# A change to a kernel

A Trainium2 kernel in Tile. Each change is traced through the code before it is run; then its result is given, and at the end why.

## The inputs

From the reference program:

~~~python
D_MODEL = 2048
BATCH = 1
SEQ = 256
DEPTH = 2
W_CONV = D_MODEL // 2
HEAD_DIM = 64
N_Q_HEADS = (D_MODEL // 2) // HEAD_DIM
N_KV_HEADS = N_Q_HEADS // 4
GQA_GROUP = N_Q_HEADS // N_KV_HEADS
W_ATT = N_Q_HEADS * HEAD_DIM
W_KV = N_KV_HEADS * HEAD_DIM
W_MIX = W_CONV + W_ATT
IN_SPLITS = [W_CONV, W_CONV, W_CONV, W_ATT, W_KV, W_KV, W_ATT]
W_IN = sum(IN_SPLITS)
CONV_WIDTH = 31
CONV_PAD = CONV_WIDTH // 2
WINDOW = 128
BLK = 128
NUM_BUCKETS = 32
MAX_DISTANCE = 128
PLE_DIM = 256
EPS = 1e-6
NEG = -1e30
N_MIXERS = 2
BLOCK = 128
NEG_INF = -1e30
RMS_EPS = 1e-6
FOX_HEAD_DIM = 64
FOX_HEADS = D_MODEL // FOX_HEAD_DIM
FOX_WIDTH = FOX_HEADS * FOX_HEAD_DIM
FOX_IN = 4 * FOX_WIDTH + FOX_HEADS
SWA_HEAD_DIM = 64
SWA_Q_HEADS = D_MODEL // SWA_HEAD_DIM
SWA_KV_HEADS = SWA_Q_HEADS // 8
SWA_GROUP = SWA_Q_HEADS // SWA_KV_HEADS
SWA_WINDOW = 128
SWA_WIDTH = SWA_Q_HEADS * SWA_HEAD_DIM
SWA_KV_WIDTH = SWA_KV_HEADS * SWA_HEAD_DIM
ROPE_THETA = 500000.0
def setup_inputs(seed=0):
    out = dict(first_inputs(seed))
    for name, value in second_inputs(seed + 1).items():
        if name != "x":
            out[name + "_2"] = value
    return out
def setup_inputs(seed=0):
    import zlib
    import numpy as np
    out = dict(_drawn_inputs(seed))
    spreads = {}
    factors = {'norm_g': 5.873,
     'conv_b': 4.519,
     'cln_g': 7.49,
     'cln_b': 8.0,
     'sink': 8.0,
     'pe_g': 4.456,
     'norm_g_2': 6.484,
     'swa_sinks_2': 35.066,
     'final_g_2': 7.501}
    for name, (base, spread) in spreads.items():
        noise = np.random.default_rng([zlib.crc32(name.encode()), seed]).standard_normal(out[name].shape)
        drawn = base * np.exp(spread * noise) if base else spread * noise
        out[name] = __import__('jax').numpy.asarray(drawn.astype(out[name].dtype))
    for name, factor in factors.items():
        out[name] = (out[name] * factor).astype(out[name].dtype)
    return out
~~~

## The kernel

This version passes the check below. Parts that the changes do not touch are left out, as marked.

~~~python
from contextlib import ExitStack
import numpy as np
import concourse.bass as bass
import concourse.tile as tile
from concourse import mybir
from concourse._compat import with_exitstack
from concourse.masks import make_identity
F32 = mybir.dt.float32
F32R = mybir.dt.float32r
AF = mybir.ActivationFunctionType
ALU = mybir.AluOpType
PSUM = bass.MemoryType.PSUM
DRAM = bass.MemoryType.DRAM
P = 128
T = 256
D = 2048
KC = D // P
NP = KC // 2
EPS = 1e-6
NEG = -1e30
TAPS = 31
PAD = TAPS // 2
AW = T + 2 * PAD
ROPE_HALF = 8
ROPE_THETA = 500000.0
CONV_PER_TICK = 4
WAIT_P, WAIT_V = 4, 2
@with_exitstack
def block_kernel(ctx: ExitStack, tc: tile.TileContext, I, out):
    nc = tc.nc
    V, A, G, PE = nc.vector, nc.scalar, nc.gpsimd, nc.tensor
    def pool(name, bufs, **kw):
        return ctx.enter_context(tc.tile_pool(name=name, bufs=bufs, **kw))
    cp = pool("const", 1)
    hp = pool("state", 1)
# ... lines 36 to 41 left out
    def work(name, shape=(P, 2, T)):
        return ap_.tile(list(shape), F32, tag=name, bufs=3 if name == "t" else 2, name=name)
    def mm_bank():
        return pp.tile([P, 2, T], F32, tag="mm", bufs=2, name="mm")
    def s_bank():
        return pp.tile([P, 2, T], F32, tag="s", bufs=2, name="s")
    def pt_bank():
        return pp.tile([P, 2, T], F32, tag="pt", bufs=2, name="pt")
    def o_bank():
        return pp.tile([P, 2, T], F32, tag="o", bufs=1, name="o")
    def cv_bank():
        return pp.tile([P, 2, T], F32, tag="cv", bufs=1, name="cv")
    def op_pair():
        hi = opp.tile([P, 2, T], F32R, tag="oh", bufs=12, name="oh")
        lo = opp.tile([P, 2, T], F32R, tag="ol", bufs=12, name="ol")
        return hi, lo
    background = []
    def start(gen, delay=0):
        background.append([delay, gen])
    def tick():
        for item in list(background):
            item[0] -= 1
            while item[0] <= 0:
                try:
                    item[0] = next(item[1])
                except StopIteration:
                    background.remove(item)
                    break
    def drain(gens=None):
        while any(gens is None or item[1] in gens for item in background):
            tick()
    h = [hp.tile([P, 2, T], F32, tag=f"h{j}", name=f"h{j}") for j in range(NP)]
    vec = cp.tile([P, 8, KC], F32, name="vec")
    cvec = cp.tile([P, 3, 2, 8], F32, name="cvec")
    sinkb = cp.tile([P, 2, 16], F32, name="sinkb")
    ssinkb = cp.tile([P, 32], F32, name="ssinkb")
    nsinkb = cp.tile([P, 2, 16], F32, name="nsinkb")
    nssinkb = cp.tile([P, 32], F32, name="nssinkb")
    bf = cp.tile([32, 1], F32, name="bf")
    mask = cp.tile([P, T], F32, name="mask")
    rbx = cp.tile([33, 16], F32, name="rbx")
    selr = cp.tile([P, 32], F32, name="selr")
    sel = cp.tile([P, 32], F32R, name="sel")
    ident = cp.tile([P, P], F32, name="ident")
    ones = cp.tile([P, 2], F32, name="ones")
    onesq = cp.tile([P, P], F32, name="onesq")
    cwh = cp.tile([P, 2, 8, TAPS], F32, name="cwh")
    chalf = cp.tile([P, 3, 2, 8], F32, name="chalf")
    peh = cp.tile([P, 2, KC], F32, name="peh")
    fgn = cp.tile([P, KC], F32, name="fgn")
    bd = dp.tile([16, 512], F32, name="bd")
    bdr = dp.tile([16, P, 512], F32, name="bdr")
    def load_h(js):
        for j in js:
            nc.sync.dma_start(out=h[j], in_=I["x"][:, 2 * j:2 * j + 2, :])
    def load_consts():
        nc.sync.dma_start(out=cvec, in_=I["cvec"])
        cw = work("t", (P, 2, 8, TAPS))
        nc.sync.dma_start(out=cw, in_=I["convw"])
        V.tensor_scalar(out=cwh, in0=cw, scalar1=0.5, scalar2=None, op0=ALU.mult)
        V.tensor_scalar(out=chalf, in0=cvec, scalar1=0.5, scalar2=None, op0=ALU.mult)
    def load_more_consts():
        onehot = work("t", (33, 512))
        nc.sync.dma_start(out=onehot, in_=I["onehot"])
        nc.sync.dma_start(out=rbx[0:32, :], in_=I["rel_bias"])
# ... lines 107 to 111 left out
        V.tensor_scalar(out=nsinkb, in0=sinkb, scalar1=-1.0, scalar2=None, op0=ALU.mult)
        V.tensor_scalar(out=nssinkb, in0=ssinkb, scalar1=-1.0, scalar2=None, op0=ALU.mult)
        V.tensor_scalar(out=peh, in0=vec[:, 2:4, :], scalar1=0.5, scalar2=None, op0=ALU.mult)
        V.tensor_tensor(out=fgn, in0=vec[:, 4, :], in1=vec[:, 5, :], op=ALU.mult)
        V.tensor_copy(out=sel, in_=selr)
        yield 2
        ps = o_bank()
        PE.matmul(out=ps[0:16].rearrange("p a t -> p (a t)"), lhsT=rbx, rhs=onehot,
                  start=True, stop=True)
        brow = work("t", (16, 512))
        V.tensor_copy(out=brow, in_=ps[0:16].rearrange("p a t -> p (a t)"))
        nc.sync.dma_start(out=bd, in_=brow)
        for g in range(4):
            yield 5
            nc.sync.dma_start(out=bdr[4 * g:4 * g + 4].rearrange("h p t -> p h t"),
                              in_=bd[None, 4 * g:4 * g + 4, :].broadcast_to([P, 4, 512]))
    def load_bias(g2):
        b = ap_.tile([P, 2, 3 * P], F32, tag="bias", bufs=2, name="bias")
        base = bdr[2 * g2:2 * g2 + 2]
        src = bass.AP(tensor=base.tensor, offset=base.offset + 127,
                      ap=[[511, P], [512 * P, 2], [1, 3 * P]])
        nc.sync.dma_start(out=b, in_=src)
        return b
    count = [0]
    early = {}
    def load_unit(src):
        raw = wp.tile([P, 1024], F32, tag="wraw", bufs=4, name="wraw")
        nc.sync.dma_start(out=raw, in_=src)
        return raw
    def unit(src, pool_every, key=None):
        raw = early.pop(key) if key in early else load_unit(src)
        hi = wp.tile([P, 1024], F32R, tag="whi", bufs=3, name="whi")
        lo = wp.tile([P, 1024], F32R, tag="wlo", bufs=3, name="wlo")
        A.copy(out=hi, in_=raw)
        count[0] += 1
        eng = G if pool_every and count[0] % pool_every == 0 else V
        eng.tensor_tensor(out=lo, in0=raw, in1=hi.bitcast(F32), op=ALU.subtract)
        return hi, lo
    def gemm_half(ps, w, chunk, a, kh, op, pool_every, first, last):
        hi, lo = unit(w[chunk, kh], pool_every, key=(w.tensor.name, w.offset, chunk, kh))
        for k in range(8):
            c = kh * 8 + k
            xh, xl = op[c // 2][0][:, c % 2, :], op[c // 2][1][:, c % 2, :]
            PE.matmul(out=ps[:, a, :], lhsT=hi[:, k * P:(k + 1) * P], rhs=xh,
                      start=(first and k == 0), stop=False)
            PE.matmul(out=ps[:, a, :], lhsT=hi[:, k * P:(k + 1) * P], rhs=xl,
                      start=False, stop=False)
        for k in range(8):
            c = kh * 8 + k
            xh = op[c // 2][0][:, c % 2, :]
            PE.matmul(out=ps[:, a, :], lhsT=lo[:, k * P:(k + 1) * P], rhs=xh,
                      start=False, stop=(last and k == 7))
        tick()
    def gemm_pair(w, pair, op, pool_every, khs=(0, 1)):
        ps = mm_bank()
        for a in range(2):
            for n, kh in enumerate(khs):
                gemm_half(ps, w, 2 * pair + a, a, kh, op, pool_every, n == 0, n == 1)
        return ps
    def gemm_two_pairs(w, pairs, op, pool_every, khs=(0, 1), before_second=None):
        ps = [mm_bank(), mm_bank()]
        order = [(0, 0, 0), (1, 0, 0), (0, 0, 1), (0, 1, 0), (0, 1, 1), (1, 0, 1), (1, 1, 0),
                 (1, 1, 1)]
        for i, (b, a, n) in enumerate(order):
            if n == 1 and before_second is not None:
                before_second()
                before_second = None
            gemm_half(ps[b], w, 2 * pairs[b] + a, a, khs[n], op, pool_every, n == 0, n == 1)
            if i == 4:
                yield ps[0]
        yield ps[1]
    def gemm_all(w, op, pool_every, khs=(0, 1), before_second=None, n=NP):
        yield from gemm_two_pairs(w, (0, 1), op, pool_every, khs, before_second)
        for j in range(2, n):
            yield gemm_pair(w, j, op, pool_every, khs)
    def gemm_tok(w, op, pool_every, second):
        pss = [mm_bank()[:, 0, :], second()[:, 0, :]]
        for u in range(4):
            hi, lo = unit(w[u], pool_every)
            for k in range(4):
                c = 4 * u + k
                for t in range(2):
                    xh = op[c // 2][0][:, c % 2, t * P:(t + 1) * P]
                    xl = op[c // 2][1][:, c % 2, t * P:(t + 1) * P]
                    wh, wl = hi[:, k * T:(k + 1) * T], lo[:, k * T:(k + 1) * T]
                    PE.matmul(out=pss[t], lhsT=xh, rhs=wh, start=(c == 0), stop=False)
                    PE.matmul(out=pss[t], lhsT=xl, rhs=wh, start=False, stop=False)
                    PE.matmul(out=pss[t], lhsT=xh, rhs=wl, start=False, stop=(c == KC - 1))
            tick()
        return pss
    def bc2(t):
        return t[:, None, :].broadcast_to([P, 2, T])
    def times_R(ps, R):
        z = work("z")
        V.tensor_tensor(out=z, in0=ps, in1=bc2(R), op=ALU.mult)
        return z
    def split_into(hi, lo, src, scale=None):
        if scale is None:
            A.copy(out=hi, in_=src)
            V.tensor_tensor(out=lo, in0=src, in1=hi.bitcast(F32), op=ALU.subtract)
        else:
            A.activation(out=hi, in_=src, func=AF.Copy, scale=scale)
            V.scalar_tensor_tensor(out=lo, in0=src, scalar=scale, in1=hi.bitcast(F32),
                                   op0=ALU.mult, op1=ALU.subtract)
    def split(src, scale=None):
        hi, lo = op_pair()
        split_into(hi, lo, src, scale)
        return hi, lo
    def scaled_split(src, gcols, on_dve=False):
        hi, lo = op_pair()
        for a in range(2):
            g = gcols[:, a:a + 1]
# ... lines 224 to 232 left out
    class SumSq:
        def __init__(self, tag="acc"):
            self.tag, self.acc = tag, None
        def add(self, src, gcols=None):
            first = self.acc is None
            if first:
                self.acc = ap_.tile([P, 2, T], F32, tag=self.tag, bufs=1, name="acc")
                sq = self.acc
            else:
                sq = work("t")
            if gcols is None:
                A.activation(out=sq, in_=src, func=AF.Square)
            else:
                for a in range(2):
                    A.activation(out=sq[:, a, :], in_=src[:, a, :], func=AF.Square,
                                 scale=gcols[:, a:a + 1])
            if not first:
                V.tensor_tensor(out=self.acc, in0=self.acc, in1=sq, op=ALU.add)
        def fold(self):
            V.tensor_tensor(out=self.acc[:, 0, :], in0=self.acc[:, 0, :], in1=self.acc[:, 1, :],
                            op=ALU.add)
        def add_chunk(self, src):
            sq = work("t", (P, T))
            A.activation(out=sq, in_=src, func=AF.Square)
            V.tensor_tensor(out=self.acc[:, 0, :], in0=self.acc[:, 0, :], in1=sq, op=ALU.add)
        def token_sums(self):
            ps = o_bank()
            for t in range(2):
                PE.matmul(out=ps[:, 0, 2 * t:2 * t + 2], lhsT=self.acc[:, 0, t * P:(t + 1) * P],
                          rhs=ones, start=True, stop=True)
            return ps[:, 0, 0:4:2]
    def rsqrt_small(v, n):
        y = sp.tile([P, n], F32, tag="rs_y", bufs=4, name="rs_y")
        iv, iy = v.bitcast(mybir.dt.int32), y.bitcast(mybir.dt.int32)
        V.tensor_scalar(out=iy, in0=iv, scalar1=1, scalar2=None, op0=ALU.arith_shift_right)
        V.tensor_scalar(out=iy, in0=iy, scalar1=-1, scalar2=0x5F3759DF, op0=ALU.mult, op1=ALU.add)
        for _ in range(3):
            t1 = sp.tile([P, n], F32, tag="rs_t", bufs=4, name="rs_t")
            V.tensor_tensor(out=t1, in0=y, in1=y, op=ALU.mult)
            V.scalar_tensor_tensor(out=t1, in0=t1, scalar=-0.5, in1=v, op0=ALU.mult, op1=ALU.mult)
            y2 = sp.tile([P, n], F32, tag="rs_y", bufs=4, name="rs_y")
# ... lines 274 to 276 left out
    def mean_eps(ps, n, extra=None):
        v = sp.tile([P, 2], F32, tag="rs_v", bufs=2, name="rs_v")
        if extra is not None:
            u = sp.tile([P, 2], F32, tag="rs_u", bufs=2, name="rs_u")
            V.tensor_tensor(out=u, in0=ps, in1=extra, op=ALU.mult)
            ps = u
        V.tensor_scalar(out=v, in0=ps, scalar1=1.0 / n, scalar2=EPS, op0=ALU.mult, op1=ALU.add)
        return v
    def rows_psum(col):
        ps = o_bank()
        for t in range(2):
            PE.transpose(out=ps[:, 0, t * P:(t + 1) * P],
                         in_=col[:, t:t + 1].broadcast_to([P, P]), identity=ident)
        return ps[:, 0, :]
    def to_rows(col, R):
        A.copy(out=R, in_=rows_psum(col))
    def row_tile(name):
        return ap_.tile([P, T], F32, tag="R", bufs=4, name=name)
    def norm_gen(ss, n, box, wait=(1, 2)):
        ss.fold()
        yield wait[0]
        box[0] = rsqrt_small(mean_eps(ss.token_sums(), n), 2)
        yield wait[1]
        R = row_tile("R")
        to_rows(box[0], R)
        box[1] = R
    def silu2(ps, R, name):
        z = times_R(ps, R)
        t = work("t")
        A.activation(out=t, in_=z, func=AF.Tanh, scale=0.5)
        g = work(name)
        V.scalar_tensor_tensor(out=g, in0=t, scalar=1.0, in1=z, op0=ALU.add, op1=ALU.mult)
        return g
    vv = ap_.tile([P, 3584], F32R, tag="vv", name="vv")
    vg = vv[:, 0:2560].rearrange("p (k g s d) -> p k g s d", k=2, g=4, s=5)
    vf = vv.rearrange("p (b k c s d) -> p b k c s d", b=2, k=2, c=2, s=7)
    kdh = ap_.tile([P, 2, 4, T], F32R, tag="kdh", name="kdh")
    kdl = ap_.tile([P, 4, T], F32R, tag="kdl", name="kdl")
    def attend_gen(q, k_of, c, mask_of, keys, gate, dst, v_of,
                   sink=None, nsink=None, extra=None, norm_on_act=False):
        sc = [s_bank(), s_bank()]
        for qt in range(2):
            n = keys[qt]
            qs = slice(qt * P, (qt + 1) * P)
            for hh in range(2):
                PE.matmul(out=sc[hh][:, qt, 0:n], lhsT=q[:, 2 * c + hh, qs],
                          rhs=k_of(hh)[0][:, 0:n], start=True, stop=False)
            for hh in range(2):
                r = slice(64 * hh, 64 * hh + 64)
                PE.matmul(out=sc[hh][:, qt, 0:n], lhsT=q[r, 2 * c + hh, qs],
                          rhs=k_of(hh)[1][:, 0:n], start=False, stop=(extra is None))
            if extra is not None:
                for hh in range(2):
                    l, r = extra(hh)
                    PE.matmul(out=sc[hh][:, qt, 0:n], lhsT=l, rhs=r[:, 0:n], start=False, stop=True)
        pr = ap_.tile([P, 2, 2, T], F32, tag="pr", bufs=2, name="pr")
        mx = sp.tile([P, 2, 2], F32, tag="mx", bufs=2, name="mx")
# ... lines 334 to 339 left out
        negm = sp.tile([P, 2, 2], F32, tag="negm", bufs=2, name="negm")
# ... lines 341 to 346 left out
        sm = sp.tile([P, 2, 2], F32, tag="sm", bufs=2, name="sm")
# ... lines 348 to 352 left out
        if sink is not None:
            es = sp.tile([P, 2, 2], F32, tag="es", bufs=2, name="es")
# ... lines 355 to 358 left out
        rd = sp.tile([P, 2, 2], F32, tag="rd", bufs=2, name="rd")
        V.reciprocal(out=rd, in_=sm)
        for hh in range(2):
            for qt in range(2):
                p, r = pr[:, hh, qt, 0:keys[qt]], rd[:, hh, qt:qt + 1]
                if norm_on_act:
                    A.activation(out=p, in_=p, func=AF.Copy, scale=r)
                else:
                    V.tensor_scalar(out=p, in0=p, scalar1=r, scalar2=None, op0=ALU.mult)
        yield WAIT_P
        pth, ptl = [], []
        for hh in range(2):
            ps = pt_bank()
            for kt in range(2):
                for qt in range(2):
                    if kt * P >= keys[qt]:
                        continue
                    PE.transpose(out=ps[:, kt, qt * P:(qt + 1) * P],
                                 in_=pr[:, hh, qt, kt * P:(kt + 1) * P], identity=ident)
            ph = ap_.tile([P, 2, T], F32R, tag="pth", bufs=2, name="pth")
            pl = ap_.tile([P, 2, T], F32R, tag="ptl", bufs=2, name="ptl")
            psf, phf, plf = (x.rearrange("p a t -> p (a t)") for x in (ps, ph, pl))
            spans = [(0, 512)] if keys[0] == T else [(0, 256), (384, 512)]
            for a, b in spans:
                A.copy(out=phf[:, a:b], in_=psf[:, a:b])
                V.tensor_tensor(out=plf[:, a:b], in0=psf[:, a:b], in1=phf[:, a:b].bitcast(F32),
                                op=ALU.subtract)
            pth.append(ph)
            ptl.append(pl)
        yield WAIT_V
        late = gate[0] is None
        while gate[0] is None:
            yield 1
        if late and c:
            yield 1
        gate_c = gate[0][:, c, :]
        o = o_bank()
        for hh in range(2):
            for kt in range(2):
                q0 = 0 if kt * P < keys[0] else P
                vhl, v0 = v_of(hh, kt)
                PE.matmul(out=o[:, hh, q0:], lhsT=vhl, rhs=pth[hh][:, kt, q0:],
                          start=(kt == 0), stop=False)
                PE.matmul(out=o[:, hh, q0:], lhsT=v0, rhs=ptl[hh][:, kt, q0:], start=False,
                          stop=(kt == 1))
        y = ap_.tile([P, T], F32, tag="y", bufs=2, name="y")
        for hh in range(2):
            r = slice(64 * hh, 64 * hh + 64)
            A.copy(out=y[r], in_=o[64 - 64 * hh:128 - 64 * hh, hh, :])
            V.tensor_tensor(out=y[r], in0=o[r, hh, :], in1=y[r], op=ALU.add)
        V.tensor_tensor(out=y, in0=y, in1=gate_c, op=ALU.mult)
        split_into(dst[0][:, c, :], dst[1][:, c, :], y, 0.5)
    def q_stack(src):
        q = ap_.tile([P, 4, T], F32R, tag="q", bufs=2, name="q")
        for hh in range(2):
            r = slice(64 * hh, 64 * hh + 64)
            o = slice(64 - 64 * hh, 128 - 64 * hh)
            A.activation(out=q[r, hh::2, :], in_=src[r], func=AF.Copy, scale=0.125)
            V.scalar_tensor_tensor(out=q[o, hh::2, :], in0=src[r], scalar=0.125,
                                   in1=q[r, hh::2, :].bitcast(F32), op0=ALU.mult,
                                   op1=ALU.subtract)
        return q
    def zero_v():
        G.memset(vv.bitcast(F32), 0.0)
    def kdup(ks):
        hi, lo = kdh[:, 0], kdl
        for s in range(2):
            r = slice(64 * s, 64 * s + 64)
            o = slice(64 - 64 * s, 128 - 64 * s)
            A.copy(out=hi[r, s::2, :], in_=ks[r])
            V.tensor_tensor(out=lo[r, s::2, :], in0=ks[r], in1=hi[r, s::2, :].bitcast(F32),
                            op=ALU.subtract)
            A.copy(out=hi[o, s::2, :], in_=ks[r])
            V.tensor_copy(out=lo[o, s::2, :], in_=lo[r, s::2, :].bitcast(F32))
    def k_gqa(g):
        return lambda hh: (kdh[:, 0, g, :], kdl[64 * hh:64 * hh + 64, g, :])
    def v_gqa(pss, rcol):
        for t in range(2):
            src = pss[t].rearrange("p (g d) -> p g d", g=4)
            for s in (1, 3):
                A.activation(out=vg[:, t, :, s, :], in_=src, func=AF.Copy, scale=rcol[:, t:t + 1])
            V.scalar_tensor_tensor(out=vg[:, t, :, 2, :], in0=src, scalar=rcol[:, t:t + 1],
                                   in1=vg[:, t, :, 1, :].bitcast(F32), op0=ALU.mult,
                                   op1=ALU.subtract)
    def v_gqa_op(g):
        def v_of(hh, kt):
            v = vg[:, kt, g].rearrange("p s d -> p (s d)")
            return v[:, 64 + 64 * hh:192 + 64 * hh], v[:, 192 - 192 * hh:320 - 192 * hh]
        return v_of
    def v_pair_op(b, c):
        def v_of(hh, kt):
            v = vf[:, b, kt, c].rearrange("p s d -> p (s d)")
            return v[:, 320 * hh:320 * hh + P], v[:, P + 64 * hh:256 + 64 * hh]
        return v_of
    class Next:
        def __init__(self, gcols, second=None):
            self.op, self.ss, self.gcols = [], SumSq("acc"), gcols
            self.second = second
            self.ss2 = SumSq("acc2") if second is not None else None
        def operand(self, j, on_dve=False):
            self.op.append(scaled_split(h[j], self.gcols[:, 2 * j:2 * j + 2], on_dve))
        def squares(self, j):
            self.ss.add(h[j])
            if self.second is not None:
                self.ss2.add(h[j], self.second[:, 2 * j:2 * j + 2])
        def __call__(self, j):
            self.operand(j)
            self.squares(j)
    def layer1(i, cur, nxt, PW=1, PO=3):
        w = I["w_in"][i]
        xop = cur.op
        VAL, GLU, AZ, Q, K, BZ = 0, 4, 8, 12, 16, 17
        apad = hp.tile([P, 8, AW], F32, tag="apad", name="apad")
        G.memset(apad[:, :, 0:PAD], 0.0)
        G.memset(apad[:, :, PAD + T:], 0.0)
        acc = [hp.tile([P, 2, T], F32, tag=f"ca{j}", name="ca") for j in range(4)]
        box = [None, None]
        if i:
            start(norm_gen(cur.ss, D, box))
        conv_ready = [0]
        def conv_gen():
            for j in range(4):
                while conv_ready[0] <= j:
                    yield 1
                cv = cv_bank()
                n = 0
                for tap in range(TAPS):
                    for a in range(2):
                        c = 2 * j + a
                        src = apad[:, c, tap:tap + T]
                        wt = cwh[:, i, c, tap:tap + 1]
                        if tap == 0:
                            V.tensor_scalar(out=cv[:, a, :], in0=src, scalar1=wt,
                                            scalar2=cvec[:, 0, i, c:c + 1], op0=ALU.mult,
                                            op1=ALU.add)
                        else:
                            V.scalar_tensor_tensor(out=cv[:, a, :], in0=src, scalar=wt,
                                                   in1=cv[:, a, :], op0=ALU.mult, op1=ALU.add)
                        n += 1
                        if n % CONV_PER_TICK == 0:
                            yield 1
                A.copy(out=acc[j], in_=cv)
            s = work("t")
            V.tensor_tensor(out=s, in0=acc[0], in1=acc[1], op=ALU.add)
            for j in range(2, 4):
                V.tensor_tensor(out=s, in0=s, in1=acc[j], op=ALU.add)
            yield 3
            ps = o_bank()
            for a in range(2):
                PE.matmul(out=ps[:, 0, :], lhsT=onesq, rhs=s[:, a, :], start=(a == 0),
                          stop=(a == 1))
            mu = row_tile("mu")
            A.activation(out=mu, in_=ps[:, 0, :], func=AF.Copy, scale=1.0 / 1024)
            lss = SumSq("acc2")
            for j in range(4):
                V.tensor_tensor(out=acc[j], in0=acc[j], in1=bc2(mu), op=ALU.subtract)
                lss.add(acc[j])
            lbox = [None, None]
            yield from norm_gen(lss, 1024, lbox, (3, 3))
            for j in range(4):
                V.tensor_tensor(out=acc[j], in0=acc[j], in1=bc2(lbox[1]), op=ALU.mult)
                t = work("t")
                for a in range(2):
                    c = 2 * j + a
                    A.activation(out=t[:, a, :], in_=acc[j][:, a, :], func=AF.Tanh,
                                 scale=chalf[:, 1, i, c:c + 1], bias=chalf[:, 2, i, c:c + 1])
                    V.tensor_scalar(out=acc[j][:, a, :], in0=acc[j][:, a, :],
                                    scalar1=cvec[:, 1, i, c:c + 1], scalar2=cvec[:, 2, i, c:c + 1],
                                    op0=ALU.mult, op1=ALU.add)
                V.scalar_tensor_tensor(out=acc[j], in0=t, scalar=1.0, in1=acc[j], op0=ALU.add,
                                       op1=ALU.mult)
                yield 1
        def conv_in(j, first=False):
            if first:
                pg, pv = None, None
                for ps in gemm_two_pairs(w, (GLU + j, VAL + j), xop, PW,
                                         before_second=lambda: None):
                    if pg is None:
                        pg = ps
                        if box[1] is None and not i:
                            pass
                        z = times_R(pg, box[1])
                        t = work("t")
                        A.activation(out=t, in_=z, func=AF.Tanh, scale=0.5)
                    else:
                        pv = ps
            else:
                pg = gemm_pair(w, GLU + j, xop, PW)
                z = times_R(pg, box[1])
                t = work("t")
                A.activation(out=t, in_=z, func=AF.Tanh, scale=0.5)
                pv = gemm_pair(w, VAL + j, xop, PW)
            z2 = times_R(pv, box[1])
            V.scalar_tensor_tensor(out=apad[:, 2 * j:2 * j + 2, PAD:PAD + T], in0=t, scalar=1.0,
                                   in1=z2, op0=ALU.add, op1=ALU.mult)
            conv_ready[0] = j + 1
        ybs, agens = [], []
        def attend(j):
            bias = [load_bias(2 * j), load_bias(2 * j + 1)]
            q = q_stack(times_R(gemm_pair(w, Q + j, xop, PW), box[1]))
            gate = [None]
            dst = op_pair()
            for c in range(2):
                hd = 4 * j + 2 * c
                b = bias[c]
                g = attend_gen(q, k_gqa(j), c,
                               lambda hh, qt, b=b: b[:, hh, P - P * qt:P - P * qt + T], (T, T),
                               gate, dst, v_gqa_op(j), sink=sinkb[:, i, hd:hd + 2],
                               nsink=nsinkb[:, i, hd:hd + 2], norm_on_act=True)
                start(g, 2 + 2 * c)
                agens.append(g)
            gate[0] = silu2(gemm_pair(w, BZ + j, xop, PW), box[1], "gate")
            ybs.append(dst)
        ea = [None]
        e = [None] * NP
        ess = SumSq("acc2")
        pq = [None]
        def ple_units(us, bank):
            if pq[0] is None:
                z = work("z")
                nc.sync.dma_start(out=z, in_=I["p"][i])
                pq[0] = ap_.tile([P, 4, T], F32R, tag="q", bufs=2, name="pq")
                split_into(pq[0][:, 0:2, :], pq[0][:, 2:4, :], z)
                yield 3
            ph, pl = pq[0][:, 0:2, :], pq[0][:, 2:4, :]
            for u in us:
                hi, lo = unit(I["w_pe"][i, u], PW)
                hi = hi.rearrange("p (k n) -> p k n", k=2)
                lo = lo.rearrange("p (k n) -> p k n", k=2)
                for b in range(2):
                    ps = bank()
                    for a in range(2):
                        cs = slice((2 * b + a) * P, (2 * b + a + 1) * P)
                        for k in range(2):
                            PE.matmul(out=ps[:, a, :], lhsT=hi[:, k, cs], rhs=ph[:, k, :],
                                      start=(k == 0), stop=False)
                            PE.matmul(out=ps[:, a, :], lhsT=hi[:, k, cs], rhs=pl[:, k, :],
                                      start=False, stop=False)
                            PE.matmul(out=ps[:, a, :], lhsT=lo[:, k, cs], rhs=ph[:, k, :],
                                      start=False, stop=(k == 1))
                    j = 2 * u + b
                    V.tensor_copy(out=e[j], in_=ps)
                    ess.add(ps)
                    yield 1
        def ple_late():
            yield from ple_units((2, 3), cv_bank)
            eb = [None, None]
            yield from norm_gen(ess, D, eb)
            for j in range(NP):
                for a in range(2):
                    V.scalar_tensor_tensor(out=e[j][:, a, :], in0=e[j][:, a, :],
                                           scalar=peh[:, i, 2 * j + a:2 * j + a + 1], in1=eb[1],
                                           op0=ALU.mult, op1=ALU.mult)
                yield 1
        if i == 0:
            gl = [None]
            def first_norm():
                for j in range(NP):
                    cur.squares(j)
                yield 1
                load_consts()
                yield from norm_gen(cur.ss, D, box, (2, 1))
                start(load_more_consts())
            start(first_norm())
        conv_in(0, first=True)
        cg = conv_gen()
        start(cg)
        kdup(times_R(gemm_pair(w, K, xop, PW), box[1]))
        v_gqa(gemm_tok(I["w_v"][i], xop, PW, s_bank), box[0])
        conv_in(1)
        attend(0)
        conv_in(2)
        conv_in(3)
        attend(1)
        attend(2)
        attend(3)
        for j in range(4):
            g = silu2(gemm_pair(w, AZ + j, xop, PW), box[1], "gate")
            if j == 0:
                g0 = g
                continue
            if j == 1:
                drain([cg])
                V.tensor_tensor(out=acc[0], in0=g0, in1=acc[0], op=ALU.mult)
                et = hp.tile([P, 4, 2, T], F32, tag="apad", name="ea")
                e[0:4] = [et[:, k] for k in range(4)]
                pg = ple_units((0, 1), cv_bank)
                start(pg, 1)
            V.tensor_tensor(out=acc[j], in0=g, in1=acc[j], op=ALU.mult)
        drain(agens + [pg])
        yas = [split(acc[j], 0.25) for j in range(4)]
        e[4:8] = [hp.tile([P, 2, T], F32, tag=f"ca{j}", name="eb") for j in range(4)]
        yop = yas + ybs
        pl = ple_late()
        start(pl, 3)
        pop = []
        for j, ps in enumerate(gemm_all(I["w_out"][i], yop, PO, khs=(1, 0))):
            V.tensor_tensor(out=h[j], in0=ps, in1=h[j], op=ALU.add)
            pop.append(split(h[j]))
        drain([pl])
        for j, ps in enumerate(gemm_all(I["w_pg"][i], pop, PO)):
            t = work("t")
            A.activation(out=t, in_=ps, func=AF.Tanh, scale=0.5)
            V.scalar_tensor_tensor(out=t, in0=t, scalar=1.0, in1=e[j], op0=ALU.add, op1=ALU.mult)
            V.tensor_tensor(out=h[j], in0=h[j], in1=t, op=ALU.add)
            nxt(j)
    ctx.enter_context(tc.manual_schedule(engines={mybir.EngineType.PE}))
    nc.sync.dma_start(out=vec, in_=I["vec"])
    wn = I["w_in"][0]
    load_h([0])
    early[(wn.tensor.name, wn.offset, 8, 0)] = load_unit(wn[8, 0])
    load_h([1, 2, 3])
    early[(wn.tensor.name, wn.offset, 0, 0)] = load_unit(wn[0, 0])
    load_h([4, 5, 6, 7])
    make_identity(nc, ident)
# ... lines 674 to 677 left out
    n0 = Next(vec[:, 0, :])
    for j in range(NP):
        n0.operand(j, on_dve=(j % 2 == 1))
    n1 = Next(vec[:, 1, :])
    layer1(0, n0, n1)
    n2 = Next(fgn, vec[:, 4, :])
    layer1(1, n1, n2)
    CK = (P, T)
    causal = lambda hh, qt: mask[:, P:T] if qt == 0 else mask
    PW, PO = 2, 3
    def y_pairs():
        eh = hp.tile([P, 4, 2, T], F32R, tag="apad", name="yh")
        return [op_pair() if j < 4 else
                (eh[:, j - 4], hp.tile([P, 2, T], F32R, tag=f"ca{j - 4}", name="yl"))
                for j in range(NP)]
    xop = n2.op
    R1 = row_tile("R1")
    R = row_tile("R")
    rcol = sp.tile([P, 2], F32, tag="rcol", name="rcol")
    def fox_norm():
        n2.ss.fold()
        n2.ss2.fold()
        yield 2
        c1 = rsqrt_small(mean_eps(n2.ss.token_sums(), D), 2)
        c1sq = sp.tile([P, 2], F32, tag="c1sq", name="c1sq")
        V.tensor_tensor(out=c1sq, in0=c1, in1=c1, op=ALU.mult)
        c2 = rsqrt_small(mean_eps(n2.ss2.token_sums(), D, extra=c1sq), 2)
        V.tensor_tensor(out=rcol, in0=c1, in1=c2, op=ALU.mult)
        yield 2
        to_rows(rcol, R)
        to_rows(c1, R1)
        zero_v()
    cneg = ap_.tile([P, T], F32R, tag="bias", bufs=2, name="cneg")
    def forget_gates():
        fraw = wp.tile([P, 1024], F32, tag="wraw", bufs=4, name="wraw")
        nc.sync.dma_start(out=fraw[:, 0:512], in_=I["w_f"])
        V.memset(fraw[:, 512:608], 0.0)
        fhi = wp.tile([P, 1024], F32R, tag="whi", bufs=3, name="whi")
        flo = wp.tile([P, 1024], F32R, tag="wlo", bufs=3, name="wlo")
        A.copy(out=fhi[:, 0:608], in_=fraw[:, 0:608])
        V.tensor_tensor(out=flo[:, 0:608], in0=fraw[:, 0:608], in1=fhi[:, 0:608].bitcast(F32),
                        op=ALU.subtract)
        fp = cv_bank()
        for c in range(KC):
            xh, xl = xop[c // 2][0][:, c % 2, :], xop[c // 2][1][:, c % 2, :]
# ... lines 723 to 727 left out
        V.tensor_tensor(out=fz, in0=fp[0:32, 0, :], in1=R[0:32, :], op=ALU.mult)
        V.tensor_scalar(out=fz, in0=fz, scalar1=bf[:, 0:1], scalar2=None, op0=ALU.add)
# ... lines 730 to 733 left out
        V.tensor_scalar(out=fz, in0=fz, scalar1=0.0, scalar2=None, op0=ALU.min)
        V.tensor_tensor(out=fa, in0=fa, in1=fz, op=ALU.subtract)
        cur, nxt = fa, fz
# ... lines 737 to 749 left out
    def k_split(ps, b):
        ks = times_R(ps, R)
        kh, kl = kdh[:, b], kdl[:, 2 * b:2 * b + 2, :]
        for hh in range(2):
            r = slice(64 * hh, 64 * hh + 64)
            o = slice(64 - 64 * hh, 128 - 64 * hh)
            A.copy(out=kh[r, hh::2, :], in_=ks[r])
            V.tensor_tensor(out=kl[r], in0=ks[r], in1=kh[r, hh::2, :].bitcast(F32),
                            op=ALU.subtract)
            A.copy(out=kh[o, hh::2, :], in_=ks[r])
        return kh, kl
    for j in range(NP):
        b = j % 2
        if j == 0:
            qk = gemm_two_pairs(w, (0, 8), xop, PW)
            q = q_stack(times_R(next(qk), R))
            kh, kl = k_split(next(qk), b)
        else:
            q = q_stack(times_R(gemm_pair(w, j, xop, PW), R))
            kh, kl = k_split(gemm_pair(w, 8 + j, xop, PW), b)
        if j == 0:
            forget_gates()
        gate = [None]
        for c in range(2):
            hd = 4 * j + 2 * c
            k_of = lambda hh, c=c, kh=kh, kl=kl: (kh[:, 2 * c + hh, :],
                                                  kl[64 * hh:64 * hh + 64, c, :])
            start(attend_gen(q, k_of, c, causal, CK, gate, yop[j], v_pair_op(b, c),
                             extra=lambda hh, hd=hd: (
                                 sel[64 * hh:64 * hh + 64, hd + hh:hd + hh + 1]
                                 .broadcast_to([64, P]), cneg[64 * hh:64 * hh + 64])),
                  (2 if j else 4) + 2 * c)
        pss = gemm_tok(I["w_foxv"][j], xop, PW, cv_bank)
        for t in range(2):
            for c in range(2):
                src = pss[t].rearrange("p (c h d) -> p c h d", c=2, h=2)[:, c]
                dh, dl, dh2 = (vf[:, b, t, c, x::4, :] for x in range(3))
                A.activation(out=dh, in_=src, func=AF.Copy, scale=rcol[:, t:t + 1])
                V.scalar_tensor_tensor(out=dl, in0=src, scalar=rcol[:, t:t + 1],
                                       in1=dh.bitcast(F32), op0=ALU.mult, op1=ALU.subtract)
                V.tensor_copy(out=dh2, in_=dh.bitcast(F32))
        gate[0] = silu2(gemm_pair(w, 16 + j, xop, PW), R, "gate")
        for a in range(2):
            V.scalar_tensor_tensor(out=h[j][:, a, :], in0=h[j][:, a, :],
                                   scalar=vec[:, 4, 2 * j + a:2 * j + a + 1], in1=R1,
                                   op0=ALU.mult, op1=ALU.mult)
    n3 = Next(vec[:, 6, :])
    for j, ps in enumerate(gemm_all(I["w_fox_out"], yop, PO, before_second=drain)):
        V.tensor_tensor(out=h[j], in0=ps, in1=h[j], op=ALU.add)
        n3(j)
    xop = n3.op
    box = [None, None]
    ropec = ap_.tile([P, T], F32, tag="bias", bufs=2, name="ropec")
    ropes = ap_.tile([P, T], F32, tag="bias", bufs=2, name="ropes")
# ... lines 804 to 806 left out
    def swa_norm():
        yield from norm_gen(n3.ss, D, box)
        V.tensor_tensor(out=ropec, in0=ropec, in1=box[1], op=ALU.mult)
        V.tensor_tensor(out=ropes, in0=ropes, in1=box[1], op=ALU.mult)
        zero_v()
    start(swa_norm())
    shuf = list(range(8, 16)) + list(range(0, 8)) + list(range(16, 32))
    def rope(ps):
        sh = work("t")
        V.stream_shuffle(out=sh, in_=ps, mask=shuf)
        z = work("z")
        V.tensor_tensor(out=z, in0=ps, in1=bc2(ropec), op=ALU.mult)
        V.tensor_tensor(out=sh, in0=sh, in1=bc2(ropes), op=ALU.mult)
        V.tensor_tensor(out=z, in0=z, in1=sh, op=ALU.add)
        return z
# ... lines 822 to 828 left out
    def swa_attend(j, q, delay):
        for c in range(2):
            hd = 4 * j + 2 * c
            start(attend_gen(q, k_gqa(j // 2), c, causal, CK, gates[j], yop[j],
                             v_gqa_op(j // 2), sink=ssinkb[:, hd:hd + 2],
                             nsink=nssinkb[:, hd:hd + 2]), delay + 2 * c)
    def swa_q(j):
        return q_stack(rope(gemm_pair(w, j, xop, PW)))
    def swa_gate(j):
        gates[j][0] = silu2(gemm_pair(w, 9 + j, xop, PW), box[1], "gate")
# ... lines 839 to 848 left out
    def final_scale(c):
        A.activation(out=h[c // 2][:, c % 2, :], in_=h[c // 2][:, c % 2, :], func=AF.Copy,
                     scale=vec[:, 7, c:c + 1])
    w = I["w_swa_out"]
    for j, ps in enumerate(gemm_all(w, yop, PO, before_second=drain, n=NP - 1)):
        V.tensor_tensor(out=h[j], in0=ps, in1=h[j], op=ALU.add)
# ... lines 855 to 859 left out
        ps, hl = mm_bank(), h[NP - 1][:, a, :]
        for kh in range(2):
            gemm_half(ps, w, KC - 2 + a, a, kh, yop, PO, kh == 0, kh == 1)
        V.tensor_tensor(out=hl, in0=ps[:, a, :], in1=hl, op=ALU.add)
        fss.add_chunk(hl)
        final_scale(KC - 2 + a)
    ps = rows_psum(rsqrt_small(mean_eps(fss.token_sums(), D), 2))
    for j in range(NP):
        V.tensor_tensor(out=h[j], in0=h[j], in1=bc2(ps), op=ALU.mult)
# ... lines 869 to 894 left out
def _chunks(w):
    n = w.shape[1] // P
    return np.ascontiguousarray(
        w.reshape(2, 8, P, n, P).transpose(3, 0, 2, 1, 4).reshape(n, 2, P, 8 * P))
def _wide(w):
    n = w.shape[1] // T
    return np.ascontiguousarray(
        w.reshape(4, 4, P, n, T).transpose(3, 0, 2, 1, 4).reshape(n, 4, P, 4 * T))
def _cols(v):
    v = v.reshape(*v.shape[:-1], v.shape[-1] // P, P)
    return np.ascontiguousarray(np.moveaxis(v, -1, 0))
def kernel(**inputs):
# ... lines 907 to 942 left out
    for name, v in arr.items():
        v = np.ascontiguousarray(v)
        arrays[f"in_{name}"] = v
        ins[name] = nc.dram_tensor(f"in_{name}", v.shape, mybir.dt.from_np(v.dtype),
                                   kind="ExternalInput").ap()
    out = nc.dram_tensor("out_0", (P, KC, T), F32, kind="ExternalOutput").ap()
# ... lines 949 to 954 left out
~~~

## The check

Each version is built for the chip and then run in the instruction-level simulator with its race detector on. The run must end, and the outputs must be finite and agree with the reference within bounds. A version can fail by a data race, a semaphore race, a deadlock, NaN or inf, wrong values, a read of memory that it has not written, or a refusal by the build. The simulator fills memory that was never written with NaN and refuses most reads of bytes that still belong to an earlier tile. Tile gives a tile its slot at its first write; tiles of one tag take their slots in the order in which the code first writes them, while other ready work may be reordered; a deadlock over slots is found when the kernel is built.

## Change 1, to the kernel above

~~~diff
--- before.py
+++ after.py
@@ -67,8 +67,9 @@
                 except StopIteration:
                     background.remove(item)
                     break
-    def drain(gens=None):
-        while any(gens is None or item[1] in gens for item in background):
+    def drain(gens=None, until=lambda: False):
+        while (not until() and
+               any(gens is None or item[1] in gens for item in background)):
             tick()
     h = [hp.tile([P, 2, T], F32, tag=f"h{j}", name=f"h{j}") for j in range(NP)]
     vec = cp.tile([P, 8, KC], F32, name="vec")
@@ -132,23 +133,24 @@
                       ap=[[511, P], [512 * P, 2], [1, 3 * P]])
         nc.sync.dma_start(out=b, in_=src)
         return b
-    count = [0]
+    share = [0.0]
     early = {}
     def load_unit(src):
         raw = wp.tile([P, 1024], F32, tag="wraw", bufs=4, name="wraw")
         nc.sync.dma_start(out=raw, in_=src)
         return raw
-    def unit(src, pool_every, key=None):
+    def unit(src, on_pool, key=None):
         raw = early.pop(key) if key in early else load_unit(src)
         hi = wp.tile([P, 1024], F32R, tag="whi", bufs=3, name="whi")
         lo = wp.tile([P, 1024], F32R, tag="wlo", bufs=3, name="wlo")
         A.copy(out=hi, in_=raw)
-        count[0] += 1
-        eng = G if pool_every and count[0] % pool_every == 0 else V
+        share[0] += on_pool
+        eng = G if share[0] >= 0.999 else V
+        share[0] -= share[0] >= 0.999
         eng.tensor_tensor(out=lo, in0=raw, in1=hi.bitcast(F32), op=ALU.subtract)
         return hi, lo
-    def gemm_half(ps, w, chunk, a, kh, op, pool_every, first, last):
-        hi, lo = unit(w[chunk, kh], pool_every, key=(w.tensor.name, w.offset, chunk, kh))
+    def gemm_half(ps, w, chunk, a, kh, op, on_pool, first, last):
+        hi, lo = unit(w[chunk, kh], on_pool, key=(w.tensor.name, w.offset, chunk, kh))
         for k in range(8):
             c = kh * 8 + k
             xh, xl = op[c // 2][0][:, c % 2, :], op[c // 2][1][:, c % 2, :]
@@ -162,13 +164,13 @@
             PE.matmul(out=ps[:, a, :], lhsT=lo[:, k * P:(k + 1) * P], rhs=xh,
                       start=False, stop=(last and k == 7))
         tick()
-    def gemm_pair(w, pair, op, pool_every, khs=(0, 1)):
+    def gemm_pair(w, pair, op, on_pool, khs=(0, 1)):
         ps = mm_bank()
         for a in range(2):
             for n, kh in enumerate(khs):
-                gemm_half(ps, w, 2 * pair + a, a, kh, op, pool_every, n == 0, n == 1)
+                gemm_half(ps, w, 2 * pair + a, a, kh, op, on_pool, n == 0, n == 1)
         return ps
-    def gemm_two_pairs(w, pairs, op, pool_every, khs=(0, 1), before_second=None):
+    def gemm_two_pairs(w, pairs, op, on_pool, khs=(0, 1), before_second=None):
         ps = [mm_bank(), mm_bank()]
         order = [(0, 0, 0), (1, 0, 0), (0, 0, 1), (0, 1, 0), (0, 1, 1), (1, 0, 1), (1, 1, 0),
                  (1, 1, 1)]
@@ -176,18 +178,18 @@
             if n == 1 and before_second is not None:
                 before_second()
                 before_second = None
-            gemm_half(ps[b], w, 2 * pairs[b] + a, a, khs[n], op, pool_every, n == 0, n == 1)
+            gemm_half(ps[b], w, 2 * pairs[b] + a, a, khs[n], op, on_pool, n == 0, n == 1)
             if i == 4:
                 yield ps[0]
         yield ps[1]
-    def gemm_all(w, op, pool_every, khs=(0, 1), before_second=None, n=NP):
-        yield from gemm_two_pairs(w, (0, 1), op, pool_every, khs, before_second)
+    def gemm_all(w, op, on_pool, khs=(0, 1), before_second=None, n=NP):
+        yield from gemm_two_pairs(w, (0, 1), op, on_pool, khs, before_second)
         for j in range(2, n):
-            yield gemm_pair(w, j, op, pool_every, khs)
-    def gemm_tok(w, op, pool_every, second):
+            yield gemm_pair(w, j, op, on_pool, khs)
+    def gemm_tok(w, op, on_pool, second):
         pss = [mm_bank()[:, 0, :], second()[:, 0, :]]
         for u in range(4):
-            hi, lo = unit(w[u], pool_every)
+            hi, lo = unit(w[u], on_pool)
             for k in range(4):
                 c = 4 * u + k
                 for t in range(2):
@@ -300,11 +302,11 @@
         R = row_tile("R")
         to_rows(box[0], R)
         box[1] = R
-    def silu2(ps, R, name):
+    def silu2(ps, R, name, g=None):
         z = times_R(ps, R)
         t = work("t")
         A.activation(out=t, in_=z, func=AF.Tanh, scale=0.5)
-        g = work(name)
+        g = work(name) if g is None else g
         V.scalar_tensor_tensor(out=g, in0=t, scalar=1.0, in1=z, op0=ALU.add, op1=ALU.mult)
         return g
     vv = ap_.tile([P, 3584], F32R, tag="vv", name="vv")
@@ -386,12 +388,6 @@
             pth.append(ph)
             ptl.append(pl)
         yield WAIT_V
-        late = gate[0] is None
-        while gate[0] is None:
-            yield 1
-        if late and c:
-            yield 1
-        gate_c = gate[0][:, c, :]
         o = o_bank()
         for hh in range(2):
             for kt in range(2):
@@ -406,7 +402,9 @@
             r = slice(64 * hh, 64 * hh + 64)
             A.copy(out=y[r], in_=o[64 - 64 * hh:128 - 64 * hh, hh, :])
             V.tensor_tensor(out=y[r], in0=o[r, hh, :], in1=y[r], op=ALU.add)
-        V.tensor_tensor(out=y, in0=y, in1=gate_c, op=ALU.mult)
+        while gate[0] is None:
+            yield 1
+        V.tensor_tensor(out=y, in0=y, in1=gate[0][:, c, :], op=ALU.mult)
         split_into(dst[0][:, c, :], dst[1][:, c, :], y, 0.5)
     def q_stack(src):
         q = ap_.tile([P, 4, T], F32R, tag="q", bufs=2, name="q")
@@ -464,7 +462,7 @@
         def __call__(self, j):
             self.operand(j)
             self.squares(j)
-    def layer1(i, cur, nxt, PW=1, PO=3):
+    def layer1(i, cur, nxt, PW=1.0, PO=0.333):
         w = I["w_in"][i]
         xop = cur.op
         VAL, GLU, AZ, Q, K, BZ = 0, 4, 8, 12, 16, 17
@@ -498,6 +496,9 @@
                         if n % CONV_PER_TICK == 0:
                             yield 1
                 A.copy(out=acc[j], in_=cv)
+            et = hp.tile([P, 4, 2, T], F32, tag="apad", name="ea")
+            e[0:4] = [et[:, k] for k in range(4)]
+            start(pe0, 2)
             s = work("t")
             V.tensor_tensor(out=s, in0=acc[0], in1=acc[1], op=ALU.add)
             for j in range(2, 4):
@@ -513,6 +514,7 @@
             for j in range(4):
                 V.tensor_tensor(out=acc[j], in0=acc[j], in1=bc2(mu), op=ALU.subtract)
                 lss.add(acc[j])
+                yield 1
             lbox = [None, None]
             yield from norm_gen(lss, 1024, lbox, (3, 3))
             for j in range(4):
@@ -527,6 +529,10 @@
                                     op0=ALU.mult, op1=ALU.add)
                 V.scalar_tensor_tensor(out=acc[j], in0=t, scalar=1.0, in1=acc[j], op0=ALU.add,
                                        op1=ALU.mult)
+                while azs[j] is None:
+                    yield 1
+                V.tensor_tensor(out=acc[j], in0=azs[j], in1=acc[j], op=ALU.mult)
+                used[0] += 1
                 yield 1
         def conv_in(j, first=False):
             if first:
@@ -569,11 +575,13 @@
                 agens.append(g)
             gate[0] = silu2(gemm_pair(w, BZ + j, xop, PW), box[1], "gate")
             ybs.append(dst)
-        ea = [None]
+        azs, used = [None] * 4, [0]
         e = [None] * NP
         ess = SumSq("acc2")
         pq = [None]
         def ple_units(us, bank):
+            while len(ybs) < 4:
+                yield 1
             if pq[0] is None:
                 z = work("z")
                 nc.sync.dma_start(out=z, in_=I["p"][i])
@@ -610,8 +618,8 @@
                                            scalar=peh[:, i, 2 * j + a:2 * j + a + 1], in1=eb[1],
                                            op0=ALU.mult, op1=ALU.mult)
                 yield 1
+        pe0 = ple_units((0, 1), cv_bank)
         if i == 0:
-            gl = [None]
             def first_norm():
                 for j in range(NP):
                     cur.squares(j)
@@ -633,19 +641,13 @@
         attend(2)
         attend(3)
         for j in range(4):
-            g = silu2(gemm_pair(w, AZ + j, xop, PW), box[1], "gate")
-            if j == 0:
-                g0 = g
-                continue
+            ps = gemm_pair(w, AZ + j, xop, PW)
             if j == 1:
-                drain([cg])
-                V.tensor_tensor(out=acc[0], in0=g0, in1=acc[0], op=ALU.mult)
-                et = hp.tile([P, 4, 2, T], F32, tag="apad", name="ea")
-                e[0:4] = [et[:, k] for k in range(4)]
-                pg = ple_units((0, 1), cv_bank)
-                start(pg, 1)
-            V.tensor_tensor(out=acc[j], in0=g, in1=acc[j], op=ALU.mult)
-        drain(agens + [pg])
+                drain(agens)
+            elif j == 2:
+                drain([cg], lambda: used[0] >= 2)
+            azs[j] = silu2(ps, box[1], "gate")
+        drain(agens + [cg, pe0])
         yas = [split(acc[j], 0.25) for j in range(4)]
         e[4:8] = [hp.tile([P, 2, T], F32, tag=f"ca{j}", name="eb") for j in range(4)]
         yop = yas + ybs
@@ -684,7 +686,7 @@
     layer1(1, n1, n2)
     CK = (P, T)
     causal = lambda hh, qt: mask[:, P:T] if qt == 0 else mask
-    PW, PO = 2, 3
+    PW, PO = 0.5, 0.333
     def y_pairs():
         eh = hp.tile([P, 4, 2, T], F32R, tag="apad", name="yh")
         return [op_pair() if j < 4 else
@@ -778,7 +780,7 @@
                              extra=lambda hh, hd=hd: (
                                  sel[64 * hh:64 * hh + 64, hd + hh:hd + hh + 1]
                                  .broadcast_to([64, P]), cneg[64 * hh:64 * hh + 64])),
-                  (2 if j else 4) + 2 * c)
+                  (2 if j else 4) - (j == NP - 1) + 2 * c)
         pss = gemm_tok(I["w_foxv"][j], xop, PW, cv_bank)
         for t in range(2):
             for c in range(2):
~~~

### Trace

1. Hunks in order.
- `drain` gains an `until` predicate.
- `count` becomes the fraction `share`; `unit` picks G or V for `lo` (tags whi, wlo).
- `gemm_*` rename that argument.
- `silu2` takes an optional `g`.
- `attend_gen` moves the gate wait from before the `o` matmuls to after `y` is summed (banks o, tags y, gate).
- `layer1`: PW and PO become fractions. `conv_gen` now allocates `et` (tag apad), starts `pe0`, yields inside the `lss` loop, and multiplies by `azs[j]` (tag gate). `ple_units` waits for four `ybs`.
- The AZ loop drains `agens` at j=1 and `cg` partly at j=2. The old `drain([cg])` before `pg` is gone.
- The attention of the last fox pass (j=7, both c) starts one tick earlier.

2. Engine share. With PW=1.0, `share` reaches 1.0 on every unit, so G is chosen and 1 is subtracted, as `count % 1 == 0` chose G. With 0.333, three units give 0.999 up to rounding, so the choice may slip by a unit. With 0.5, every second unit goes to G. G only touches `raw`, `hi` and `lo`, all in SBUF, so the Trainium skill's ban on GpSimd in PSUM is not touched. This closes.

3. Gate wait. Is `gate[0]` read while None? `while gate[0] is None: yield 1` stands directly before `in1=gate[0][:, c, :]`. The `o` reads already happened, so the single o bank is not held across that wait. This closes for the printed lines.

4. Gate slots (bufs=2). Writes go a0, a1, a2, a3, az0, az1, az2, az3. az0 needs a2's slot, az1 a3's, az2 az0's, az3 az1's. `drain(agens)` stands before az1 is written; `used[0] >= 2` stands before az2, so acc[0] and acc[1] have consumed az0 and az1. For az0, attention 2 starts on ticks 2 and 4 of its BZ product; the printed waits of 4 and 2 put its `y` before AZ0. That count assumes no further yield in the omitted lines of `attend_gen`. No cycle shows here.

5. Tick times of `conv_gen`, counted from `start(cg)`. Each pair of chunks does 62 instructions and yields at n=4,...,60, that is 15 times.
- K takes ticks 1-4, `gemm_tok` 5-8, conv_in(1) 9-16, attend(0) 17-24, conv_in(2) 25-32, conv_in(3) 33-40, attend(1) 41-48, attend(2) 49-56, attend(3) 57-64, AZ0 65-68, AZ1 69-72.
- j=0 runs ticks 1-16, and finds `conv_ready` still 1. j=1 runs 17-32 and again waits. j=2 runs 33-48, and j=3 starts within tick 48 and ends at tick 63.
- At tick 63: `et` is allocated, `start(pe0, 2)`, `s` is summed, `yield 3`.

6. After that, `cg` goes on at tick 66: the `onesq` matmuls, `mu`, then `lss = SumSq("acc2")` and `lss.add(acc[0])`. With the new `yield 1`, j=1, 2, 3 fall on ticks 67, 68, 69. At tick 70 `norm_gen` folds and yields 3. At tick 73 `token_sums` issues the two matmuls that read `lss.acc`.

7. `pe0`, appended during tick 63, drops to 1 at tick 64 and runs at tick 65, when `ybs` has four entries. It writes z and `pq`, then yields 3. At tick 68 comes u=0, b=0: matmuls into `cv_bank()`, `V.tensor_copy(out=e[0], in_=ps)`, `ess.add(ps)`, `yield 1`. At tick 69 comes b=1, at 70 and 71 u=1.

8. `et` and the conv reads: does e[0] overwrite apad too early? Every conv read of apad is traced by tick 63, so the slot's release follows them and the tick 68 write waits for it. The last cv tile is released by `A.copy(out=acc[j], in_=cv)`. This is closed. The z tile for p reuses Q3's z, consumed by `q_stack`; `pq` reuses q2, whose score matmuls were traced in attend(2). Closed too.

9. Question: can `lss` and `ess` live at the same time? Both are `SumSq("acc2")`, and `add` allocates `tag=self.tag, bufs=1`. In the old code `drain([cg])` preceded `start(pg, 1)`, so all `lss` readers were traced before the first `ess` write. That order has been removed. Now `lss` first writes acc2 at tick 66, and `ess` first writes it at tick 68, while `lss` is still read until the tick 73 matmuls.

10. Following the wait:
- `ess.add(ps)` at tick 68 is `A.activation(out=sq, in_=src, func=AF.Square)` with `sq = self.acc`, the new acc2 tile. It needs the single slot, which is released only after the tick 73 `token_sums` matmuls.
- That activation is also a reader of the cv tile. `cv_bank` has bufs=1, so the cv tile of b=0 is not released until it has run.
- The b=1 matmuls at tick 69 are the first write of the next cv tile; they wait for that release.
- `manual_schedule(engines={mybir.EngineType.PE})` keeps PE in the written order, so the tick 73 matmuls stand behind those of tick 69.
The ring is: PE tick 69 → cv release → Square into `ess.acc` → acc2 release → PE tick 73 → PE tick 69.

11. Can another order escape it? First writes of one tag follow the code, so `ess` cannot take acc2 before `lss`. If it could, `ess.acc` would be held until `ple_late`, still later on PE. Reordering on A or V does not help, because every edge is a slot release or PE order. Ticks 66-73 depend on printed lines only: the omitted lines of `attend_gen` shift neither `cg` nor `pe0`. Layer 0 already meets it.

12. Other places. Can the Python drains spin for ever? At j=2 `azs[0]` and `azs[1]` are set, so `used` reaches 2; the final drain has all four. This closes. The last fox pass's delay of 1+2c still starts c=0 at the first `gemm_tok` tick, after q and kh are made.

13. Forecast: the acc2/cv/PE ring is certain on every schedule and is found over slots when the kernel is built, before any value is compared. No competing race or bad value stands earlier. The expected outcome is a deadlock.

Verdict before the run: it deadlocks (chance of passing: 4 in 100).

### Result

The version deadlocked.

~~~text
DeadlockException: Deadlock detected!
Tile bias_8112 (needed by I-8113, InstDMACopy from kernel.py::134) is waiting for a slot of tag 'bias' (without tag= or offset=, a tile's tag is its name) of pool 'attn' (bufs=2); all of that tag's slots are held by bias_7120, bias_7122.
Tile apad_6263 (needed by I-6264, InstMemset from kernel.py::470) is waiting for a slot of tag 'apad' (without tag= or offset=, a tile's tag is its name) of pool 'state' (bufs=1); all of that tag's slots are held by ea_3222.
Tile acc_3511 (needed by I-3512, InstActivation from kernel.py::246) is waiting for a slot of tag 'acc2' of pool 'attn' (bufs=1); all of that tag's slots are held by acc_3368.
Tile cv_3554 (needed by I-3555, InstMatmult from kernel.py::601) is waiting for a slot of tag 'cv' (without tag= or offset=, a tile's tag is its name) of pool 'psum' (bufs=1); all of that tag's slots are held by cv_3497.
Tile whi_3644 (needed by I-3646, InstTensorCopy from kernel.py::146) is waiting for a slot of tag 'whi' (without tag= or offset=, a tile's tag is its name) of pool 'weights' (bufs=3); all of that tag's slots are held by whi_3493, whi_3573, whi_3621.
Tile wraw_3809 (needed by I-3810, InstDMACopy from kernel.py::140) is waiting for a slot of tag 'wraw' (without tag= or offset=, a tile's tag is its name) of pool 'weights' (bufs=4); all of that tag's slots are held by wraw_3642, wraw_3689, wraw_3726, wraw_3779.
If the tiles on a line above must be live at the same time, raise bufs= for their tag or give some of them another tag.
  line 951, in kernel: with tile.TileContext(nc) as tc:
~~~

## Trying a fix

Steps 9 and 10 found it: acc_3368 is `lss`, acc_3511 the first `ess` square, and cv_3554 waits for cv_3497, which that square still reads. The sums need separate slots; "acc" is idle here, between the tokens sums of `cur.ss` and the first square of `nxt.ss`.

~~~diff
--- before.py
+++ after.py
@@ -511,5 +511,5 @@
             mu = row_tile("mu")
             A.activation(out=mu, in_=ps[:, 0, :], func=AF.Copy, scale=1.0 / 1024)
-            lss = SumSq("acc2")
+            lss = SumSq("acc")
             for j in range(4):
                 V.tensor_tensor(out=acc[j], in0=acc[j], in1=bc2(mu), op=ALU.subtract)
~~~

`ess` now takes acc2 at tick 68 without waiting for `lss`, so its square releases cv. Under "acc", `cur.ss` was read long before and `nxt.ss` starts only after `cg` is drained, so no bytes are added and no new ring appears. The remaining risk is the moved gate wait: in the SWA heads, whose order is left out, V operands or the two y slots may have relied on the earlier wait. Chance of passing: 77 in 100.

The patched version passed the check.

The run confirms that giving the two sums separate slots lets the version build and pass; it was not run on a chip. The patch cures the fault and gives up no overlap: `pe0` still runs beside `conv_gen`. The forecast's doubt about the SWA heads guessed at left-out lines; the pass shows no failure there. The moved gate wait and the fractional Pool share were not tested alone. The printed code shows no second place to mend.

## Why change 1 failed

The deciding rule comes from the code and Tile's slot rule: tiles of one tag share its `bufs` slots, and a slot is free only after the last use of its tile. A reader on PE, kept in written order, cannot run ahead of matmuls written before it, and here those wait for that slot through the cv tile that the first `ess` square must read. Before the change `drain([cg])` stood before `start(pg, 1)`, so every `lss` read was written before the first `ess` write.

On a chip. The build stops while the instructions are being ordered, so no program exists and nothing reaches a chip.

The trace in hindsight. The forecast was right, and by the real cause. Step 10 decided it, with step 9 naming the removed order. The counts of steps 5 to 7 hold when recounted: 62 instructions give 15 yields per pair, `start(pe0, 2)` falls in tick 63, `lss` lives from tick 66 to the matmuls of tick 73, and `ess` begins at tick 68. The apad line, with `ea_3222` still held, fits step 11's statement that layer 0 already stalls. The gate-slot count of step 4 leans on left-out lines of `attend_gen`, as it says, and the deadlock did not test it or the fraction rounding of step 2; the patched version carries both unchanged and passed.

To carry over. When a drain between two background generators is removed, list each tag that both use and whose live tiles can now outnumber its `bufs`, and check whether the last use of the tile that holds the slot is now written, on an engine kept in written order, behind work that depends, directly or through another tile's slot, on the tile that waits for it.
